# A change to a kernel

A Trainium2 kernel in raw Bass. Each change is traced through the code before it is run; then its result is given, and at the end why.

## The inputs

From the reference program:

~~~python
D_MODEL = 1024
BATCH = 1
SEQ = 2048
DEPTH = 2
DEC_BATCH = 8
DEC_SEQ = 16
PAST_LEN = 256
CHUNK = 64
WINDOW = 128
WINDOW_CHUNKS = WINDOW // CHUNK
N_A_LAYERS = DEPTH // 2
N_B_LAYERS = DEPTH - N_A_LAYERS
A_HEAD_DIM = 64
A_HEADS = D_MODEL // A_HEAD_DIM
A_DECAY_RANK = 64
A_ICLR_RANK = 64
B_HEAD_DIM = 64
B_HEADS = D_MODEL // B_HEAD_DIM
B_KV_HEADS = 4
B_GROUP = B_HEADS // B_KV_HEADS
B_WIDTH = B_HEADS * B_HEAD_DIM
PLE_DIM = 256
DEEPNORM_ALPHA = (2.0 * DEPTH) ** 0.25
DEEPNORM_BETA = (8.0 * DEPTH) ** -0.25
LN_EPS = 1e-5
GN_EPS = 64e-5
NEG_INF = -1e30
kernel_name = "yoco_rwkv7_swa_sink_stream_step"
~~~

The reference program's inputs, by name, type and shape:

~~~text
x_prompt: float32 [1, 2048, 1024]
x_sample: float32 [8, 16, 1024]
p_prompt: float32 [2, 1, 2048, 256]
p_sample: float32 [2, 8, 16, 256]
state_a_shift: float32 [1, 8, 1024]
state_a_wkv: float32 [1, 8, 16, 64, 64]
cache_k: float32 [8, 128, 4, 64]
cache_v: float32 [8, 128, 4, 64]
a_mu: float32 [1, 6, 1024]
a_w_in: float32 [1, 4, 1024, 1024]
a_w0: float32 [1, 1024]
a_w_w1: float32 [1, 1024, 64]
a_w_w2: float32 [1, 64, 1024]
a_a0: float32 [1, 1024]
a_w_a1: float32 [1, 1024, 64]
a_w_a2: float32 [1, 64, 1024]
a_k_k: float32 [1, 1024]
a_k_a: float32 [1, 1024]
a_r_k: float32 [1, 16, 64]
a_gn_g: float32 [1, 1024]
a_gn_b: float32 [1, 1024]
a_w_out: float32 [1, 1024, 1024]
kv_ln_g: float32 [1024]
kv_ln_b: float32 [1024]
w_kv: float32 [1024, 512]
b_w_in: float32 [1, 1024, 2048]
b_sinks: float32 [1, 16]
b_w_out: float32 [1, 1024, 1024]
ln_g: float32 [2, 1024]
ln_b: float32 [2, 1024]
ple_w_proj: float32 [2, 256, 1024]
ple_w_gate: float32 [2, 1024, 1024]
~~~

## The kernel

This version passes the check below. Parts that the changes do not touch are left out, as marked.

~~~python
from contextlib import ExitStack
import concourse.bass as bass
from concourse import mybir
F32 = mybir.dt.float32
F16 = mybir.dt.float16
ALU = mybir.AluOpType
ACT = mybir.ActivationFunctionType
X = mybir.AxisListType.X
P = 128
D = 1024
NB = D // P
HALF = D // 2
HB = NB // 2
# ... lines 14 to 17 left out
PLE = 256
DEC = 8
DSEQ = 16
# ... lines 21 to 24 left out
def wait(eng, sem, value):
    if isinstance(value, int) and value <= 0:
        return
    eng.wait_ge(sem, value)
def tiles(eng, prompt_tiles, step):
    pairs = prompt_tiles // 2
    step(0, 0)
    step(1, 1)
    if pairs > 2:
        with eng.Fori(1, pairs - 1) as p:
            step(p * 2, 0)
            step(p * 2 + 1, 1)
    step(prompt_tiles - 2, 0)
    step(prompt_tiles - 1, 1)
    step(prompt_tiles, 0)
def of_parity(t, par, each):
    return t // 2 * each if isinstance(t, int) else (t - par) * (each // 2)
def is_sample(t, prompt_tiles):
    return isinstance(t, int) and t == prompt_tiles
# ... lines 44 to 51 left out
    def __init__(self, nc, ctx):
        self.all = ctx.enter_context(nc.sbuf_tensor("masks", [P, len(self.NAMES), P], F32))
        self.totals = ctx.enter_context(nc.sbuf_tensor("totals", [P, 2], F32))
        self.seq_rows = ctx.enter_context(nc.sbuf_tensor("seq_rows", [P, DEC], F32))
    def __getitem__(self, name):
        return self.all[:, self.NAMES.index(name), :]
def build_masks(nc, m):
    made = ExitStack()
    with made:
        order = made.enter_context(nc.semaphore("mask_order"))
        made.callback(clear_semaphores, nc, [order])
        block = made.enter_context(nc.Block())
# ... lines 64 to 109 left out
    block = nc.Block()
    with block:
        @block.gpsimd
        def _(pool):
            for s in sems:
                pool.sem_clear(s)
def gemm(nc, out, xT, w, cols, first_wait=None):
    n = w.shape[1]
    for j in range(n):
        last = nc.tensor.matmul(out, xT[:, j, :], w[:, j, cols], start=(j == 0), stop=(j == n - 1))
    return last
# ... lines 121 to 129 left out
        src = x_rows[start:start + P, :] if isinstance(t, int) else x_rows[bass.ds(start, P), :]
        eng.dma_start(dst[:, :], src).then_inc(sem, 16)
SAMPLE_LOADS = 2 + DEC
def phase_a1(nc, m, io, T):
    with ExitStack() as ctx:
        def sb(name, shape):
            return ctx.enter_context(nc.sbuf_tensor("a1_" + name, shape, F32))
        sems = []
        def sem(name):
            sems.append(ctx.enter_context(nc.semaphore("a1_" + name)))
            return sems[-1]
# ... lines 141 to 144 left out
        mu_rows, mu = sb("mu_rows", [6 * NB, P]), sb("mu", [P, 6, NB])
        x, dx = sb("x", [P, D]), sb("dx", [P, D])
        xT, dT = sb("xT", [P, NB, P]), sb("dT", [P, NB, P])
# ... lines 148 to 153 left out
        at, bh, kh, rt = (twice(n) for n in ("at", "bh", "kh", "rt"))
# ... lines 155 to 159 left out
        bank = lambda name: ctx.enter_context(nc.psum_tensor("a1_" + name, [P, 512], F32))
        pzw, pza, pk, pr, pcum, plow, pin, pout = (
            bank(n) for n in ("pzw", "pza", "pk", "pr", "pcum", "plow", "pin", "pout"))
        w_loaded, small_loaded, x_loaded = sem("w_loaded"), sem("small_loaded"), sem("x_loaded")
# ... lines 164 to 179 left out
        out_filled, out_staged = sem("out_filled"), sem("out_staged")
# ... lines 181 to 192 left out
        block = ctx.enter_context(nc.Block())
# ... lines 194 to 233 left out
            def step(t, par_):
                if not is_sample(t, T):
                    load_x(t + 1)
                if not (isinstance(t, int) and t == 0):
                    store_unit(t - 1, 1)
                store_unit(t, 0)
# ... lines 240 to 249 left out
        def _(pe):
            pe.wait_ge(small_loaded, 16 * 7)
            nc.tensor.transpose(plow[:, 0:6 * NB], mu_rows[:, :], m["ident"][0:6 * NB, 0:6 * NB]).then_inc(mu_filled, 1)
            def turn_in(t, g):
# ... lines 254 to 258 left out
                src = x if g % 2 == 0 else dx
# ... lines 260 to 273 left out
            def turn_out(t, h, g):
                u = t * 2 + h
                src, ready = ((kh, kh_ready), (rt, rt_ready), (bh, bh_ready), (at, at_ready))[g]
# ... lines 277 to 339 left out
        def _(act):
# ... lines 341 to 414 left out
        def _(pool):
# ... lines 416 to 441 left out
        def _(dve):
# ... lines 443 to 455 left out
            def unit(t, par_, h):
# ... lines 457 to 494 left out
                wait(dve, out_filled, (u - 1) * 4)
# ... lines 496 to 505 left out
                nc.vector.tensor_tensor(at[h][:, :], kkn[:, :], ee[h][:, :], ALU.mult).then_inc(at_ready, 1)
# ... lines 507 to 513 left out
                nc.vector.memset(dec[h][:, :, :], 1.0).then_inc(ready0, 1)
            make_dx(0)
            dve.wait_ge(mu_ready, 1)
# ... lines 517 to 553 stand in the diff
            return of_parity(t, par_, 32) + (16 * SAMPLE_LOADS if is_sample(t, T) else 32)
        @block.sync
        def _(sp):
            sp.dma_start(mu_rows[:, :], io["a_mu"][0].rearrange("m (j p) -> (m j) p", p=P)).then_inc(mu_loaded, 16)
            def load_x(t, par_):
                wait(sp, in_filled, (t - 1) * 4)
                src = io["x_sample"].rearrange("b i d -> (b i) d") if is_sample(t, T) else io["x_prompt"][0][rows(t), :]
                sp.dma_start(x[par_][:, :], src).then_inc(x_loaded[par_], 16)
                if isinstance(t, int) and t == 0:
                    sp.wait_ge(zero_row, 1)
                load_previous_rows(nc, sp, t, is_sample(t, T), io["x_prompt"][0], io["x_sample"],
                                   io["state_a_shift"], dx[par_], x_loaded[par_])
# ... lines 566 to 576 stand in the diff
                if not is_sample(t, T) and not (isinstance(t, int) and t == T - 1):
                    load_x(t + 2, par_)
                for h in range(2):
                    cols = slice(h * HALF, (h + 1) * HALF)
                    sp.wait_ge(v_ready, t * 2 + (h + 1))
                    sp.dma_start(io["tok_v"][rows(t), cols], v[:, cols]).then_inc(v_stored, 16)
                    sp.wait_ge(gmul_ready, t * 2 + (h + 1))
                    sp.dma_start(io["gate_mul"][rows(t), cols], gmul[:, cols]).then_inc(gmul_stored, 16)
                    sp.wait_ge(gadd_ready, t * 2 + (h + 1))
                    sp.dma_start(io["gate_add"][rows(t), cols], gadd[:, cols]).then_inc(gadd_stored, 16)
            tiles(sp, T, step)
            for stored in (v_stored, gmul_stored, gadd_stored):
                sp.wait_ge(stored, 32 * (T + 1))
        @block.tensor
        def _(pe):
            pe.wait_ge(mu_loaded, 16)
            nc.tensor.transpose(pin[:, 0:6 * NB], mu_rows[:, :], m["ident"][0:6 * NB, 0:6 * NB]).then_inc(mu_filled, 1)
            pe.wait_ge(mu_ready, 1)
            def turn_in(t, par_, grp):
# ... lines 596 to 600 left out
                src = x[par_] if grp % 2 == 0 else dx[par_]
                for i in range(HB):
# ... lines 603 to 621 stand in the diff
            for grp in range(4):
                turn_in(0, 0, grp)
            tiles(pe, T, step)
        @block.scalar
        def _(act):
            act.wait_ge(mu_filled, 1)
            nc.scalar.copy(mu[:, :, :].rearrange("p m j -> p (m j)"), pin[:, 0:6 * NB]).then_inc(mu_ready, 1)
# ... lines 629 to 638 stand in the diff
                    act.wait_ge(v_filled, t * 2 + (h + 1))
                    wait(act, v_stored, t * 32)
                    wait(act, bv_ready, t * 2)
                    nc.scalar.copy(v[:, cols], pv[h][:, :]).then_inc(v_ready, 1)
                    if not is_sample(t, T):
                        take_in(t + 1, 3 if h else 0)
# ... lines 645 to 656 stand in the diff
            def make_dx(t, par_):
                dve.wait_ge(x_loaded[par_], loads_of(t, par_))
                nc.vector.tensor_tensor(dx[par_][:, :], dx[par_][:, :], x[par_][:, :], ALU.subtract).then_inc(dx_ready, 1)
# ... lines 660 to 670 stand in the diff
                for h in range(2):
                    n = t * 2 + (h + 1)
                    cols = slice(h * HALF, (h + 1) * HALF)
# ... lines 674 to 677 left out
                    nc.vector.tensor_tensor(gadd[:, cols].rearrange("p (h n) -> p h n", n=HD),
                                            v[:, cols].rearrange("p (h n) -> p h n", n=HD), b, ALU.mult).then_inc(bv_ready, 1)
                    dve.wait_ge(bv_ready, n)
                    nc.vector.tensor_tensor(gadd[:, cols], gadd[:, cols], par[:, 1, cols], ALU.add).then_inc(sum_ready, 1)
                    if h == 1 and not is_sample(t, T):
# ... lines 683 to 685 left out
                    nc.vector.tensor_tensor(gmul[:, cols], g[:, cols], par[:, 0, cols], ALU.mult).then_inc(gmul_ready, 1)
                    dve.wait_ge(sum_ready, n)
# ... lines 688 to 694 stand in the diff
STAGES = 7
CHAIN_PLAN = [[("x", j) for j in range(4, NB)], [None] * 4 + [("sa", j) for j in range(NB)],
              [None] * 2 + [("o", j) for j in range(4)], [("o", j) for j in range(4, NB)],
              [None] * 4 + [("p", j) for j in range(NB)], [], []]
def phase_a3(nc, m, io, T, sample=False):
    with ExitStack() as ctx:
        pre = "s3_" if sample else "a3_"
        bufs = 1 if sample else 2
        def sb(name, shape, dtype=F32):
            return ctx.enter_context(nc.sbuf_tensor(pre + name, shape, dtype))
        sems = []
        def sem(name):
            sems.append(ctx.enter_context(nc.semaphore(pre + name)))
            return sems[-1]
# ... lines 709 to 717 left out
        tok = sb("tok", [P, 3, D])
        gates = sb("gates", [P, 2, D])
# ... lines 720 to 731 left out
        bank = lambda name: ctx.enter_context(nc.psum_tensor(pre + name, [P, 512], F32))
# ... lines 733 to 747 left out
        out_filled, out_ready, state_stored = sem("out_filled"), sem("out_ready"), sem("state_stored")
# ... lines 749 to 759 left out
        block = ctx.enter_context(nc.Block())
# ... lines 761 to 773 left out
        def _(sp):
# ... lines 775 to 786 left out
            if sample:
                for j in range(NB):
                    for e in range(2):
                        wait(sp, bd_ready[e], j - 1)
                    for b in range(DEC):
                        src = io["state_a_wkv"][0, b, 2 * j:2 * j + 2, :, :].rearrange("e v k -> (e v) k")
# ... lines 793 to 795 left out
            def step(t, par_):
                if has_chain(t):
                    if has_tile(t) and not (isinstance(t, int) and t == steps - 1):
                        sp.wait_ge(o_filled, t)
                        sp.wait_ge(f_ready, t)
                        load_factors(t + 1, 1 - par_)
                    if has_tile(t):
                        sp.wait_ge(p_filled, t)
                        load_tok(t)
                    sp.wait_ge(y_ready, t)
                    sp.dma_start(io["mixed"][rows(t + (tile0 - 1)), :], tmp[:, :]).then_inc(y_stored, 16)
                    if has_tile(t):
                        load_gates(t)
# ... lines 809 to 823 left out
        def _(pe):
# ... lines 825 to 837 left out
            def turn(t, par_):
                for b in range(4):
                    pe.wait_ge(nega_ready, t * 4 + (b + 1))
                    pe.wait_ge(sc_taken, t * SCORE_USES + (NH + b - 1))
                    for i in range(4):
                        last = nc.tensor.transpose(psc[b % 2][:, i * P:(i + 1) * P], sc[par_][:, 4 * b + i, 0, :], m["ident"])
                    last.then_inc(sc_filled, 1)
# ... lines 845 to 993 left out
        def _(act):
# ... lines 995 to 1004 left out
            def take(dst, ready, scale=1.0):
                for i in range(2):
                    nc.scalar.mul(dst[:, i * HALF:(i + 1) * HALF], pch[i][:, :], scale).then_inc(ready, 1)
# ... lines 1008 to 1028 left out
            def step(t, par_):
                parts = ["x", "sa", None, "o", None, "square", "root"] if has_chain(t) else [None] * STAGES
                for l in range(STAGES):
                    if has_tile(t) and l < len(levels):
                        take_tu(t, l)
                    if parts[l]:
                        chain(t, parts[l])
# ... lines 1036 to 1042 left out
        def _(pool):
# ... lines 1044 to 1120 left out
        def _(dve):
# ... lines 1122 to 1182 left out
            def step(t, par_):
# ... lines 1184 to 1188 left out
                parts = [None, None, None, None, "mean", "state", "rstd"] if has_chain(t) else [None] * STAGES
# ... lines 1190 to 1243 left out
    phase_a3(nc, m, io, T, sample=True)
class Uses:
    def __init__(self, order, full=2):
        self.order, self.full = order, full
        self.n = len(order(full))
        assert self.n % 2 == 0
# ... lines 1250 to 1261 left out
class Norm:
    def __init__(self, nc, sb, sem, name, gain, bias):
        self.nc, self.gain, self.bias = nc, gain, bias
        self.stats, self.mv, self.rstd = sb(name + "_stats", [P, 2, 6]), sb(name + "_mv", [P, 2]), sb(name + "_rstd", [P, 1])
        self.pause = sb(name + "_pause", [P, 1])
        self.stats_ready, self.mv_ready, self.var_ready = sem(name + "_stats"), sem(name + "_mv"), sem(name + "_var")
        self.std_ready, self.rstd_ready = sem(name + "_std"), sem(name + "_rstd")
        self.scaled_ready, self.gained_ready, self.done_ready = sem(name + "_scaled"), sem(name + "_gained"), sem(name + "_done")
    def statistics(self, dve, buf, n):
        nc = self.nc
        for h in range(2):
            nc.vector.bn_stats(self.stats[:, h, :], buf[:, h * HALF:(h + 1) * HALF]).then_inc(self.stats_ready, 1)
# ... lines 1274 to 1278 left out
    def root(self, act, n):
        act.wait_ge(self.var_ready, n + 1)
        self.nc.scalar.activation(self.rstd[:, :], self.rstd[:, :], ACT.Sqrt).then_inc(self.std_ready, 1)
    def scale(self, dve, dst, src, n):
# ... lines 1283 to 1286 left out
        nc.vector.tensor_scalar(dst, src, self.mv[:, 0:1], self.rstd[:, 0:1], ALU.subtract, ALU.mult).then_inc(self.scaled_ready, 1)
    def apply(self, pool, buf, n):
# ... lines 1289 to 1292 left out
        nc.gpsimd.tensor_tensor(buf, buf, self.bias, ALU.add).then_inc(self.done_ready, 1)
def phase_out(nc, m, io, T, layer):
    shared = layer == 0
# ... lines 1296 to 1318 stand in the diff
        out_filled, z_ready = sem("out_filled"), sem("z_ready")
        gate_filled, sig_ready, proj_filled, u_ready, x1_ready = (
            sem(n) for n in ("gate_filled", "sig_ready", "proj_filled", "u_ready", "x1_ready"))
        kv_filled, kv_ready, kv_stored = sem("kv_filled"), sem("kv_ready"), sem("kv_stored")
        x1_stored = [sem(f"x1_stored{i}") for i in range(2)]
        norm = Norm(nc, sb, sem, "ln", par[:, 0, :], par[:, 1, :])
        kv_norm = Norm(nc, sb, sem, "kvln", par[:, 2, :], par[:, 3, :])
        def has(t):
            return not isinstance(t, int) or 0 <= t <= T
# ... lines 1328 to 1339 stand in the diff
        def _(sp):
            def load_y(t, par_):
                sp.dma_start(y[par_][:, :], source[rows(t), :]).then_inc(y_loaded[par_], 16)
            def load_xp(t, par_):
                sample = is_sample(t, T)
                src = (io["x1"][rows(t), :] if not shared else io["x_sample"].rearrange("b i d -> (b i) d") if sample
                       else io["x_prompt"][0][rows(t), :])
                sp.dma_start(x[par_][:, :], src).then_inc(xp_loaded[par_], 16)
# ... lines 1348 to 1365 stand in the diff
                    load_y(t + 2, par_)
                if has(t - 1) and not (isinstance(t, int) and t == 0):
                    if has(t + 1):
                        sp.wait_ge(turn_filled, turned(t, "p1"))
                        load_xp(t + 1, 1 - par_)
                    sp.wait_ge(x1_ready, t)
                    dst = (io["x1"][rows(t - 1), :] if shared else io["y_sample"].rearrange("b i d -> (b i) d")
                           if is_sample(t - 1, T) else io["y_prompt"][0][rows(t - 1), :])
                    sp.dma_start(dst, z[1 - par_][:, :]).then_inc(x1_stored[1 - par_], 16)
                if has_kv(t - 2):
                    sp.wait_ge(kv_ready, t - 1)
                    sp.dma_start(io["kv"][rows(t - 2), :], kv[:, :]).then_inc(kv_stored, 16)
                    if isinstance(t, int) and t in (T + 1, T + 2):
                        for i, name in enumerate(("prompt_k", "prompt_v") if t == T + 1 else ("sample_k", "sample_v")):
                            dst = io[name].rearrange("a b h d -> (a b) (h d)")
                            sp.dma_start(dst, kv[:, i * 256:(i + 1) * 256]).then_inc(kv_stored, 16)
            iterations(sp, T, step)
            if shared:
                sp.wait_ge(kv_stored, 16 * (T + 1) + 64)
            sp.wait_ge(x1_stored[0], 16 * (T // 2 + 1))
            sp.wait_ge(x1_stored[1], 16 * (T // 2))
        @block.tensor
        def _(pe):
            def turn(src, n, i, value):
                wait(pe, turn_taken, value - 2)
                for k in range(n):
                    j = i * n + k
# ... lines 1393 to 1437 stand in the diff
            iterations(pe, T, step)
        @block.scalar
# ... lines 1440 to 1476 stand in the diff
                if has_kv(t - 1):
                    kv_norm.apply(pool, c[:, :], t - 1)
# ... lines 1479 to 1485 stand in the diff
                    if shared:
                        wait(dve, kv_norm.scaled_ready, t - 1)
                    for h in range(2):
                        cols = slice(h * HALF, (h + 1) * HALF)
                        dve.wait_ge(out_filled, t * 2 + (h + 1))
                        nc.vector.scalar_tensor_tensor(out=z[par_][:, cols], in0=x[par_][:, cols], scalar=ALPHA,
                                                       in1=pout[h][:, :], op0=ALU.mult, op1=ALU.add).then_inc(z_ready, 1)
# ... lines 1493 to 1504 stand in the diff
                if has_kv(t - 1):
                    dve.wait_ge(x1_ready, t)
# ... lines 1507 to 1512 stand in the diff
def phase_out_b(nc, m, io, T):
    phase_out(nc, m, io, T, 1)
PAIRS = NH // 2
# ... lines 1516 to 1519 left out
def attention_constants():
# ... lines 1521 to 1524 left out
    row = np.arange(P)
    head = (row // DSEQ * 2)[:, None, None] + np.arange(2)[None, :, None]
    dist = np.abs((row % DSEQ)[:, None, None] + P - np.arange(KEYS)[None, None, :])
    bias = (-np.array(SLOPES)[head] * dist).astype(np.float32)
    return {"near": near, "sample_bias": np.ascontiguousarray(bias)}
def phase_b(nc, m, io, T):
    with ExitStack() as ctx:
        def sb(name, shape):
            return ctx.enter_context(nc.sbuf_tensor("b_" + name, shape, F32))
        sems = []
        def sem(name):
            sems.append(ctx.enter_context(nc.semaphore("b_" + name)))
            return sems[-1]
# ... lines 1538 to 1546 left out
        s, pT = twice("s", [P, 2, 2 * P]), twice("pT", [P, 4, P])
# ... lines 1548 to 1552 left out
        bank = lambda name: ctx.enter_context(nc.psum_tensor("b_" + name, [P, 512], F32))
        ps, pturn, po = ([bank(f"{n}{i}") for i in range(2)] for n in ("ps", "pturn", "po"))
        pq, pg = bank("pq"), bank("pg")
        w_loaded, const_loaded, x_loaded, k_loaded, v_loaded = (
# ... lines 1557 to 1559 left out
        turn_filled, turn_taken = sem("turn_filled"), sem("turn_taken")
        q_filled, q_ready, gate_filled, th_ready, gate_ready = (
# ... lines 1562 to 1584 left out
        FIRST = 6
        def turned(t, what):
            if isinstance(t, int) and t < 0:
                return {"x1": FIRST, "k1": 4}[what]
            return turns.before(t, what) + (FIRST + 1)
        ctx.callback(clear_semaphores, nc, sems)
        block = ctx.enter_context(nc.Block())
        @block.sync
        def _(sp):
# ... lines 1594 to 1601 left out
            wv = io["b_w_in"][0].rearrange("(j p) n -> p j n", p=P)
# ... lines 1603 to 1646 left out
        def _(pe):
            def turn(i, pieces, value):
                wait(pe, turn_taken, value - 2)
                for src, n, col in pieces:
                    last = nc.tensor.transpose(pturn[i][0:src.shape[1], col:col + n], src, m["ident"][0:n, 0:n])
                last.then_inc(turn_filled, 1)
# ... lines 1653 to 1781 left out
        def _(act):
            def take(i, pieces, value):
                act.wait_ge(turn_filled, value)
                for dst, src in pieces:
                    last = nc.scalar.copy(dst, src)
                last.then_inc(turn_taken, 1)
# ... lines 1788 to 1945 left out
    T = seq // P
# ... lines 1947 to 1957 left out
    arrays, io = {}, {}
# ... lines 1959 to 1961 left out
        io[name] = nc.dram_tensor("in_" + name, a.shape, mybir.dt.from_np(a.dtype), kind="ExternalInput").ap()
    for name, a in attention_constants().items():
        arrays["in_" + name] = a
        io[name] = nc.dram_tensor("in_" + name, a.shape, F32, kind="ExternalInput").ap()
    seq = inputs["x_prompt"].shape[1]
    outs = outputs_of(seq)
    for name, shape in outs:
        io[name] = nc.dram_tensor("out_" + name, shape, F32, kind="ExternalOutput").ap()
    for name, shape in scratch_of(seq + P):
        io[name] = nc.dram_tensor(name, shape, F32).ap()
# ... lines 1972 to 1974 left out
~~~

## The check

Each version is built for the chip and then run in the instruction-level simulator with its race detector on. The run must end, and the outputs must be finite and agree with the reference within bounds. A version can fail by a data race, a semaphore race, a deadlock, NaN or inf, wrong values, a read of memory that it has not written, or a refusal by the build. The simulator fills memory that was never written with NaN and refuses most reads of bytes that still belong to an earlier tile.

## Change 1, to the kernel above

~~~diff
--- before.py
+++ after.py
@@ -517,37 +517,79 @@
             mix_rk(0, 0)
             dve.wait_ge(w_loaded, 16 * 7)
             tiles(dve, T, lambda t, par_: (unit(t, par_, 0), unit(t, par_, 1)))
+FP22 = mybir.dt.float32r
+BF16 = mybir.dt.bfloat16
+def gemm_of_parts(nc, out, x, w, cols):
+    (high, low, rough), (w_high, w_low) = x, w
+    n = w_high.shape[1]
+    for j in range(n):
+        nc.tensor.matmul(out, high[:, j, :], w_high[:, j, cols], start=(j == 0), stop=False)
+        nc.tensor.matmul(out, low[:, j, :], w_high[:, j, cols], start=False, stop=False)
+        last = nc.tensor.matmul(out, rough[:, j, :], w_low[:, j, cols], start=False, stop=(j == n - 1))
+    return last
+class WeightCuts:
+    PIECES = HB
+    def __init__(self, nc, sem, parts, room):
+        self.nc, self.parts, self.room = nc, parts, room
+        self.loaded = [sem(f"piece_loaded{i}") for i in range(len(room))]
+        self.high_ready, self.low_ready = sem("cut_high"), sem("cut_low")
+    def pieces(self, i):
+        src, high, low, cols = self.parts[i]
+        for k in range(self.PIECES):
+            n, at = i * self.PIECES + k, slice(2 * k, 2 * k + 2)
+            room = self.room[n % len(self.room)][:, :].rearrange("p (j c) -> p j c", j=2)
+            yield n, src[:, at, cols], high[:, at, cols], low[:, at, cols], room
+    def load(self, sp, i):
+        for n, src, _, _, room in self.pieces(i):
+            wait(sp, self.low_ready, n - len(self.room) + 1)
+            sp.dma_start(room, src).then_inc(self.loaded[n % len(self.room)], 16)
+    def take_high(self, act, i):
+        for n, _, high, _, room in self.pieces(i):
+            act.wait_ge(self.loaded[n % len(self.room)], 16 * (n // len(self.room) + 1))
+            self.nc.scalar.copy(high, room).then_inc(self.high_ready, 1)
+    def take_low(self, dve, i):
+        for n, _, high, low, room in self.pieces(i):
+            dve.wait_ge(self.high_ready, n + 1)
+            self.nc.vector.tensor_tensor(low, room, high.bitcast(F32), ALU.subtract).then_inc(self.low_ready, 1)
+    def wait_for(self, eng, i):
+        eng.wait_ge(self.low_ready, (i + 1) * self.PIECES)
 def phase_a2(nc, m, io, T):
     with ExitStack() as ctx:
-        def sb(name, shape):
-            return ctx.enter_context(nc.sbuf_tensor("a2_" + name, shape, F32))
+        def sb(name, shape, dtype=F32):
+            return ctx.enter_context(nc.sbuf_tensor("a2_" + name, shape, dtype))
         sems = []
         def sem(name):
             sems.append(ctx.enter_context(nc.semaphore("a2_" + name)))
             return sems[-1]
-        wv, wg = sb("wv", [P, NB, D]), sb("wg", [P, NB, D])
+        wv, wg = sb("wv", [P, NB, D], FP22), sb("wg", [P, NB, D], FP22)
+        wv_low, wg_low = sb("wv_low", [P, NB, D], BF16), sb("wg_low", [P, NB, D], BF16)
         par = sb("par", [P, 2, D])
         mu_rows, mu = sb("mu_rows", [6 * NB, P]), sb("mu", [P, 6, NB])
         x = [sb(f"x{i}", [P, D]) for i in range(2)]
         dx = [sb(f"dx{i}", [P, D]) for i in range(2)]
         xT, dT = sb("xT", [P, NB, P]), sb("dT", [P, NB, P])
-        mix_v = [sb(f"mix_v{i}", [P, NB, P]) for i in range(2)]
-        mix_g = [sb(f"mix_g{i}", [P, NB, P]) for i in range(2)]
+        whole = sb("whole", [P, NB, P])
+        mix_v, mix_g = ([(sb(f"{n}_high{i}", [P, NB, P], FP22), sb(f"{n}_low{i}", [P, NB, P], FP22), sb(f"{n}_rough{i}", [P, NB, P], BF16))
+                         for i in range(2)] for n in ("mix_v", "mix_g"))
         bonus = [sb(f"bonus{i}", [P, NH]) for i in range(2)]
         v, g, gmul, gadd = (sb(n, [P, D]) for n in ("v", "g", "gmul", "gadd"))
         bank = lambda name: ctx.enter_context(nc.psum_tensor("a2_" + name, [P, 512], F32))
         pv, pg, pin = [bank("pv0"), bank("pv1")], [bank("pg0"), bank("pg1")], bank("pin")
-        w_loaded, mu_loaded, par_loaded = sem("w_loaded"), sem("mu_loaded"), sem("par_loaded")
+        mu_loaded, par_loaded = sem("mu_loaded"), sem("par_loaded")
         x_loaded = [sem(f"x_loaded{i}") for i in range(2)]
         bonus_loaded = [sem(f"bonus_loaded{i}") for i in range(2)]
         zero_row = sem("zero_row")
         mu_filled, mu_ready, dx_ready = sem("mu_filled"), sem("mu_ready"), sem("dx_ready")
         in_filled, in_taken = sem("in_filled"), sem("in_taken")
-        mixv_ready, mixg_ready = sem("mixv_ready"), sem("mixg_ready")
+        mix_ready, high_ready, low_ready, rough_ready = (sem(n) for n in ("mix_ready", "mix_high", "mix_low", "mix_rough"))
         v_filled, g_filled = sem("v_filled"), sem("g_filled")
         v_ready, g_ready = sem("v_ready"), sem("g_ready")
         gmul_ready, gadd_ready, bv_ready, sum_ready = (sem(n) for n in ("gmul_ready", "gadd_ready", "bv_ready", "sum_ready"))
         v_stored, gmul_stored, gadd_stored = sem("v_stored"), sem("gmul_stored"), sem("gadd_stored")
+        halves = [slice(h * HALF, (h + 1) * HALF) for h in range(2)]
+        blocks = lambda w: w.rearrange("(j p) n -> p j n", p=P)
+        cuts = WeightCuts(nc, sem, [(blocks(io["a_w_in"][0, i]), w, w_low, halves[h]) for h in range(2)
+                                    for i, w, w_low in ((2, wv, wv_low), (3, wg, wg_low))], (gmul, gadd, v, g))
         ctx.callback(clear_semaphores, nc, sems)
         block = ctx.enter_context(nc.Block())
         def loads_of(t, par_):
@@ -566,11 +608,10 @@
                 wait(sp, gadd_ready, (t - 1) * 2)
                 sp.dma_start(bonus[par_][:, :], io["bonus"][rows(t), :]).then_inc(bonus_loaded[par_], 16)
             load_x(0, 0)
-            for src, dst in ((io["a_w_in"][0, 2], wv), (io["a_w_in"][0, 3], wg)):
-                for h in range(2):
-                    cols = slice(h * HALF, (h + 1) * HALF)
-                    sp.dma_start(dst[:, :, cols], src.rearrange("(j p) n -> p j n", p=P)[:, :, cols]).then_inc(w_loaded, 16)
+            cuts.load(sp, 0)
             load_x(1, 1)
+            for i in range(1, 4):
+                cuts.load(sp, i)
             for i, name in enumerate(("a_gn_g", "a_gn_b")):
                 sp.dma_start(par[:, i, :], io[name].to_broadcast([P, D])).then_inc(par_loaded, 16)
             def step(t, par_):
@@ -603,19 +644,24 @@
                     j = (grp // 2) * HB + i
                     last = nc.tensor.transpose(pin[:, i * P:(i + 1) * P], src[:, j * P:(j + 1) * P], m["ident"])
                 last.then_inc(in_filled, 1)
+            def wait_for_mix(t, i):
+                pe.wait_ge(low_ready, t * 2 + (i + 1))
+                pe.wait_ge(rough_ready, t * 2 + (i + 1))
             def step(t, par_):
                 for h in range(2):
                     cols = slice(h * HALF, (h + 1) * HALF)
                     if isinstance(t, int) and t == 0:
-                        pe.wait_ge(w_loaded, 16 * 4)
-                    pe.wait_ge(mixv_ready, t + 1)
+                        cuts.wait_for(pe, 2 * h)
+                    wait_for_mix(t, 0)
                     wait(pe, v_ready, t * 2 - (1 - h))
-                    gemm(nc, pv[h][:, :], mix_v[par_], wv, cols).then_inc(v_filled, 1)
+                    gemm_of_parts(nc, pv[h][:, :], mix_v[par_], (wv, wv_low), cols).then_inc(v_filled, 1)
                     if not is_sample(t, T):
                         turn_in(t + 1, 1 - par_, 3 if h else 0)
-                    pe.wait_ge(mixg_ready, t + 1)
+                    if isinstance(t, int) and t == 0:
+                        cuts.wait_for(pe, 2 * h + 1)
+                    wait_for_mix(t, 1)
                     wait(pe, g_ready, t * 2 - (1 - h))
-                    gemm(nc, pg[h][:, :], mix_g[par_], wg, cols).then_inc(g_filled, 1)
+                    gemm_of_parts(nc, pg[h][:, :], mix_g[par_], (wg, wg_low), cols).then_inc(g_filled, 1)
                     if not is_sample(t, T) and h == 0:
                         turn_in(t + 1, 1 - par_, 1)
                         turn_in(t + 1, 1 - par_, 2)
@@ -629,10 +675,16 @@
             def take_in(t, grp):
                 act.wait_ge(in_filled, t * 4 + (grp + 1))
                 if grp == 0:
-                    wait(act, mixg_ready, t)
+                    wait(act, mix_ready, t * 2)
                 dst = xT if grp % 2 == 0 else dT
                 half = slice((grp // 2) * HB, (grp // 2 + 1) * HB)
                 nc.scalar.copy(dst[:, half, :].rearrange("p j t -> p (j t)"), pin[:, :]).then_inc(in_taken, 1)
+            def high_and_rough(t, par_):
+                for i, mix in enumerate((mix_v, mix_g)):
+                    act.wait_ge(mix_ready, t * 2 + (i + 1))
+                    nc.scalar.copy(mix[par_][0][:, :, :], whole[:, :, :]).then_inc(high_ready, 1)
+                    act.wait_ge(high_ready, t * 2 + (i + 1))
+                    nc.scalar.copy(mix[par_][2][:, :, :], mix[par_][0][:, :, :].bitcast(F32)).then_inc(rough_ready, 1)
             def step(t, par_):
                 for h in range(2):
                     cols = slice(h * HALF, (h + 1) * HALF)
@@ -645,12 +697,27 @@
                     act.wait_ge(g_filled, t * 2 + (h + 1))
                     wait(act, gadd_ready, t * 2)
                     nc.scalar.activation(g[:, cols], pg[h][:, :], ACT.Silu).then_inc(g_ready, 1)
+                    if not is_sample(t, T) and h == 1:
+                        high_and_rough(t + 1, 1 - par_)
                     if not is_sample(t, T) and h == 0:
                         take_in(t + 1, 1)
                         take_in(t + 1, 2)
             for grp in range(4):
                 take_in(0, grp)
+            cuts.take_high(act, 0)
+            high_and_rough(0, 0)
+            for i in range(1, 4):
+                cuts.take_high(act, i)
+            cuts.wait_for(act, 3)
             tiles(act, T, step)
+        @block.gpsimd
+        def _(pool):
+            def step(t, par_):
+                for i, mix in enumerate((mix_v, mix_g)):
+                    high, low, _ = mix[par_]
+                    pool.wait_ge(high_ready, t * 2 + (i + 1))
+                    nc.gpsimd.tensor_tensor(low[:, :, :], whole[:, :, :], high[:, :, :].bitcast(F32), ALU.subtract).then_inc(low_ready, 1)
+            tiles(pool, T, step)
         @block.vector
         def _(dve):
             nc.vector.memset(dx[0][0:1, :], 0.0).then_inc(zero_row, 1)
@@ -660,11 +727,12 @@
             def mixes(t, par_):
                 dve.wait_ge(in_taken, t * 4 + 4)
                 wait(dve, g_filled, t * 2 - 2)
-                for dst, row, ready in ((mix_v[par_], 3, mixv_ready), (mix_g[par_], 5, mixg_ready)):
+                for i, row in enumerate((3, 5)):
+                    wait(dve, low_ready, t * 2 + i)
                     for j in range(NB):
-                        last = nc.vector.scalar_tensor_tensor(out=dst[:, j, :], in0=dT[:, j, :], scalar=mu[:, row, j:j + 1],
+                        last = nc.vector.scalar_tensor_tensor(out=whole[:, j, :], in0=dT[:, j, :], scalar=mu[:, row, j:j + 1],
                                                               in1=xT[:, j, :], op0=ALU.mult, op1=ALU.add)
-                    last.then_inc(ready, 1)
+                    last.then_inc(mix_ready, 1)
             def step(t, par_):
                 if not is_sample(t, T):
                     make_dx(t + 1, 1 - par_)
@@ -688,7 +756,11 @@
                     nc.vector.tensor_tensor(gadd[:, cols], gadd[:, cols], g[:, cols], ALU.mult).then_inc(gadd_ready, 1)
             make_dx(0, 0)
             dve.wait_ge(mu_ready, 1)
+            cuts.take_low(dve, 0)
             mixes(0, 0)
+            for i in range(1, 4):
+                cuts.take_low(dve, i)
+            cuts.wait_for(dve, 3)
             dve.wait_ge(par_loaded, 32)
             tiles(dve, T, step)
 SCORE_USES = NH + 4
@@ -1296,23 +1368,35 @@
     source = io["mixed" if shared else "gated"]
     w_out_src = io["a_w_out" if shared else "b_w_out"][0]
     with ExitStack() as ctx:
-        def sb(name, shape):
-            return ctx.enter_context(nc.sbuf_tensor(f"out{layer}_" + name, shape, F32))
+        def sb(name, shape, dtype=F32):
+            return ctx.enter_context(nc.sbuf_tensor(f"out{layer}_" + name, shape, dtype))
         sems = []
         def sem(name):
             sems.append(ctx.enter_context(nc.semaphore(f"out{layer}_" + name)))
             return sems[-1]
-        w_out, w_gate, w_kv = sb("w_out", [P, NB, D]), sb("w_gate", [P, NB, D]), sb("w_kv", [P, NB, HALF])
+        w_out = sb("w_out", [P, NB, D], FP22)
+        w_out_low = sb("w_out_low", [P, NB, D], BF16)
+        gate_cut = not shared
+        w_gate = sb("w_gate", [P, NB, D], FP22 if gate_cut else F32)
+        if gate_cut:
+            w_gate_low = sb("w_gate_low", [P, NB, D], BF16)
+        if shared:
+            w_kv, cT, kv = sb("w_kv", [P, NB, HALF]), sb("cT", [P, NB, P]), sb("kv", [P, HALF])
         w_proj = sb("w_proj", [P, PLE // P, D])
         par = sb("par", [P, 4, D])
         x, y, z = ([sb(f"{n}{i}", [P, D]) for i in range(2)] for n in ("x", "y", "z"))
         p = [sb(f"p{i}", [P, PLE]) for i in range(2)]
-        yT, zT, cT, pT = sb("yT", [P, NB, P]), sb("zT", [P, NB, P]), sb("cT", [P, NB, P]), sb("pT", [P, PLE // P, P])
-        sig, c, kv = sb("sig", [P, D]), sb("c", [P, D]), sb("kv", [P, HALF])
+        cut = lambda name: (sb(name + "_high", [P, NB, P], FP22), sb(name + "_low", [P, NB, P], FP22), sb(name + "_rough", [P, NB, P], BF16))
+        yT = cut("yT")
+        zT = cut("zT") if gate_cut else sb("zT", [P, NB, P])
+        pT = sb("pT", [P, PLE // P, P])
+        sig, c = sb("sig", [P, D]), sb("c", [P, D])
         bank = lambda name: ctx.enter_context(nc.psum_tensor(f"out{layer}_" + name, [P, 512], F32))
         pout, pgate, pturn = ([bank(f"{n}{i}") for i in range(2)] for n in ("pout", "pgate", "pturn"))
         pproj, pkv = bank("pproj"), bank("pkv")
-        out_w_loaded, w_loaded = sem("out_w_loaded"), sem("w_loaded")
+        gate_w_loaded = [sem(f"gate_w_loaded{i}") for i in range(2)]
+        w_loaded = sem("w_loaded")
+        y_high, y_rough, z_high, z_rough = (sem(n) for n in ("y_high", "y_rough", "z_high", "z_rough"))
         y_loaded = [sem(f"y_loaded{i}") for i in range(2)]
         xp_loaded = [sem(f"xp_loaded{i}") for i in range(2)]
         turn_filled, turn_taken = sem("turn_filled"), sem("turn_taken")
@@ -1328,12 +1412,17 @@
         def has_kv(t):
             return shared and has(t)
         def order(t):
-            return ((["c0", "c1"] if has_kv(t - 2) else []) + (["z0", "z1", "p0", "p1"] if has(t - 1) else [])
+            return ((["z0", "z1", "p0", "p1"] if has(t - 1) else []) + (["c0", "c1"] if has_kv(t - 2) else [])
                     + (["y0", "y1"] if has(t + 1) else []))
         turns = Uses(order)
         FIRST = 2
         def turned(t, what):
             return turns.before(t, what) + (FIRST + 1)
+        halves = [slice(h * HALF, (h + 1) * HALF) for h in range(2)]
+        blocks = lambda w: w.rearrange("(j p) n -> p j n", p=P)
+        cuts = WeightCuts(nc, sem, [(blocks(w_out_src), w_out, w_out_low, halves[h]) for h in range(2)]
+                          + ([(blocks(io["ple_w_gate"][layer]), w_gate, w_gate_low, halves[h]) for h in range(2)] if gate_cut else []),
+                          (sig, c, z[1]))
         ctx.callback(clear_semaphores, nc, sems)
         block = ctx.enter_context(nc.Block())
         @block.sync
@@ -1348,18 +1437,21 @@
                 src = io["p_sample"][layer].rearrange("b i d -> (b i) d") if sample else io["p_prompt"][layer, 0][rows(t), :]
                 sp.dma_start(p[par_][:, :], src).then_inc(xp_loaded[par_], 16)
             load_y(0, 0)
-            blocks = lambda w: w.rearrange("(j p) n -> p j n", p=P)
             for h in range(2):
-                cols = slice(h * HALF, (h + 1) * HALF)
-                sp.dma_start(w_out[:, :, cols], blocks(w_out_src)[:, :, cols]).then_inc(out_w_loaded, 16)
+                cuts.load(sp, h)
             load_xp(0, 0)
             load_y(1, 1)
             load_xp(1, 1)
             for i, v in enumerate((io["ln_g"][layer:layer + 1, :], io["ln_b"][layer:layer + 1, :], io["kv_ln_g"].unsqueeze(0), io["kv_ln_b"].unsqueeze(0))):
                 sp.dma_start(par[:, i, :], v.to_broadcast([P, D])).then_inc(w_loaded, 16)
-            sp.dma_start(w_gate[:, :, :], blocks(io["ple_w_gate"][layer])).then_inc(w_loaded, 16)
+            for h in range(2):
+                if gate_cut:
+                    cuts.load(sp, 2 + h)
+                    continue
+                sp.dma_start(w_gate[:, :, halves[h]], blocks(io["ple_w_gate"][layer])[:, :, halves[h]]).then_inc(gate_w_loaded[h], 16)
             sp.dma_start(w_proj[:, :, :], blocks(io["ple_w_proj"][layer])).then_inc(w_loaded, 16)
-            sp.dma_start(w_kv[:, :, :], blocks(io["w_kv"])).then_inc(w_loaded, 16)
+            if shared:
+                sp.dma_start(w_kv[:, :, :], blocks(io["w_kv"])).then_inc(w_loaded, 16)
             def step(t, par_):
                 if has(t + 2):
                     wait(sp, turn_filled, FIRST if isinstance(t, int) and t == 0 else turned(t - 1, "y1"))
@@ -1393,45 +1485,54 @@
                     last = nc.tensor.transpose(pturn[i][:, k * P:(k + 1) * P], src[:, j * P:(j + 1) * P], m["ident"])
                 last.then_inc(turn_filled, 1)
             def step(t, par_):
-                for h in range(2):
-                    if has(t):
-                        if h == 0:
-                            pe.wait_ge(turn_taken, FIRST if isinstance(t, int) and t == 0 else turned(t - 1, "y1"))
-                        if isinstance(t, int) and t == 0:
-                            pe.wait_ge(out_w_loaded, 16 * 2)
-                        wait(pe, z_ready, t * 2 - (1 - h))
-                        gemm(nc, pout[h][:, :], yT, w_out, slice(h * HALF, (h + 1) * HALF)).then_inc(out_filled, 1)
-                if has_kv(t - 2):
-                    pe.wait_ge(kv_norm.done_ready, t - 1)
-                    for i in range(2):
-                        turn(c, HB, i, turned(t, f"c{i}"))
-                if isinstance(t, int) and t == 1:
-                    pe.wait_ge(w_loaded, 16 * 7)
                 if has(t - 1):
                     pe.wait_ge(norm.done_ready, t)
                     for i in range(2):
                         turn(z[1 - par_], HB, i, turned(t, f"z{i}"))
-                if has_kv(t - 2):
-                    pe.wait_ge(turn_taken, turned(t, "c1"))
-                    wait(pe, kv_ready, t - 2)
-                    gemm(nc, pkv[:, :], cT, w_kv, slice(0, HALF)).then_inc(kv_filled, 1)
+                for h in range(2):
+                    if has(t):
+                        if isinstance(t, int) and t == 0:
+                            cuts.wait_for(pe, h)
+                        pe.wait_ge(turn_taken, FIRST if isinstance(t, int) and t == 0 else turned(t - 1, "y1"))
+                        pe.wait_ge(y_rough, t + 1)
+                        wait(pe, z_ready, t * 2 - (1 - h))
+                        gemm_of_parts(nc, pout[h][:, :], yT, (w_out, w_out_low), halves[h]).then_inc(out_filled, 1)
                 if has(t - 1):
                     pe.wait_ge(xp_loaded[1 - par_], of_parity(t - 1, 1 - par_, 32) + 32)
                     for i in range(2):
                         turn(p[1 - par_], 1, i, turned(t, f"p{i}"))
                 for h in range(2):
                     cols = slice(h * HALF, (h + 1) * HALF)
+                    if isinstance(t, int) and t == 1:
+                        if gate_cut:
+                            cuts.wait_for(pe, 2 + h)
+                        else:
+                            pe.wait_ge(gate_w_loaded[h], 16)
+                        pe.wait_ge(w_loaded, 16 * (6 if shared else 5))
                     if has(t - 1):
                         pe.wait_ge(turn_taken, turned(t, "z1"))
                         wait(pe, sig_ready, t * 2 - (3 - h))
-                        gemm(nc, pgate[h][:, :], zT, w_gate, cols).then_inc(gate_filled, 1)
+                        if gate_cut:
+                            pe.wait_ge(z_rough, t)
+                            last = gemm_of_parts(nc, pgate[h][:, :], zT, (w_gate, w_gate_low), cols)
+                        else:
+                            last = gemm(nc, pgate[h][:, :], zT, w_gate, cols)
+                        last.then_inc(gate_filled, 1)
                         pe.wait_ge(turn_taken, turned(t, "p1"))
                         wait(pe, u_ready, t * 2 - (2 - h))
                         gemm(nc, pproj[:, :], pT, w_proj, cols).then_inc(proj_filled, 1)
+                    if has_kv(t - 2) and h == 0:
+                        pe.wait_ge(kv_norm.done_ready, t - 1)
+                        for i in range(2):
+                            turn(c, HB, i, turned(t, f"c{i}"))
                     if has(t + 1) and h == 0:
                         pe.wait_ge(y_loaded[1 - par_], of_parity(t + 1, 1 - par_, 16) + 16)
                         for i in range(2):
                             turn(y[1 - par_], HB, i, turned(t, f"y{i}"))
+                if has_kv(t - 2):
+                    pe.wait_ge(turn_taken, turned(t, "c1"))
+                    wait(pe, kv_ready, t - 2)
+                    gemm(nc, pkv[:, :], cT, w_kv, slice(0, HALF)).then_inc(kv_filled, 1)
             pe.wait_ge(y_loaded[0], 16)
             for i in range(2):
                 turn(y[0], HB, i, i + 1)
@@ -1440,37 +1541,58 @@
         def _(act):
             def take(dst, i, n, value):
                 act.wait_ge(turn_filled, value)
+                wait(act, turn_taken, value - 1)
                 nc.scalar.copy(dst[:, i * n:(i + 1) * n, :].rearrange("p j t -> p (j t)"), pturn[i][:, 0:n * P]).then_inc(turn_taken, 1)
+            def take_high(parts, i, value, ready):
+                act.wait_ge(turn_filled, value)
+                nc.scalar.copy(parts[0][:, i * HB:(i + 1) * HB, :].rearrange("p j t -> p (j t)"), pturn[i][:, :]).then_inc(ready, 1)
+            def rough(parts, high, ready, n):
+                act.wait_ge(high, n * 2)
+                nc.scalar.copy(parts[2][:, :, :], parts[0][:, :, :].bitcast(F32)).then_inc(ready, 1)
             def step(t, par_):
-                for name, dst, n, here in (("c", cT, HB, has_kv(t - 2)), ("z", zT, HB, has(t - 1))):
-                    if here:
-                        for i in range(2):
-                            take(dst, i, n, turned(t, f"{name}{i}"))
-                if has_kv(t - 2):
-                    act.wait_ge(kv_filled, t - 1)
-                    wait(act, kv_stored, t * 16 - 32 + (32 if is_sample(t - 2, T) else 0))
-                    nc.scalar.copy(kv[:, :], pkv[:, :]).then_inc(kv_ready, 1)
+                if has(t - 1):
+                    for i in range(2):
+                        if gate_cut:
+                            take_high(zT, i, turned(t, f"z{i}"), z_high)
+                        else:
+                            take(zT, i, HB, turned(t, f"z{i}"))
+                    if gate_cut:
+                        rough(zT, z_high, z_rough, t)
+                if has(t):
+                    norm.root(act, t)
+                if isinstance(t, int) and t == 0 and gate_cut:
+                    for i in (2, 3):
+                        cuts.take_high(act, i)
                 if has(t - 1):
                     for i in range(2):
                         take(pT, i, 1, turned(t, f"p{i}"))
-                if has(t):
-                    norm.root(act, t)
                 for h in range(2):
                     if has(t - 1):
                         act.wait_ge(gate_filled, t * 2 - (1 - h))
                         wait(act, x1_ready, t - 1)
                         nc.scalar.activation(sig[:, h * HALF:(h + 1) * HALF], pgate[h][:, :], ACT.Sigmoid).then_inc(sig_ready, 1)
+                    if has_kv(t - 2) and h == 0:
+                        for i in range(2):
+                            take(cT, i, HB, turned(t, f"c{i}"))
                     if has(t + 1) and h == 0:
                         for i in range(2):
-                            take(yT, i, HB, turned(t, f"y{i}"))
+                            take_high(yT, i, turned(t, f"y{i}"), y_high)
+                        rough(yT, y_high, y_rough, t + 2)
                 if has_kv(t - 1):
                     kv_norm.root(act, t - 1)
+                if has_kv(t - 2):
+                    act.wait_ge(kv_filled, t - 1)
+                    wait(act, kv_stored, t * 16 - 32 + (32 if is_sample(t - 2, T) else 0))
+                    nc.scalar.copy(kv[:, :], pkv[:, :]).then_inc(kv_ready, 1)
             for i in range(2):
-                take(yT, i, HB, i + 1)
+                take_high(yT, i, i + 1, y_high)
+            rough(yT, y_high, y_rough, 1)
+            for h in range(2):
+                cuts.take_high(act, h)
             iterations(act, T, step)
         @block.gpsimd
         def _(pool):
-            pool.wait_ge(w_loaded, 16 * 7)
+            pool.wait_ge(w_loaded, 16 * (6 if shared else 5))
             def step(t, par_):
                 if has(t):
                     norm.apply(pool, z[par_][:, :], t)
@@ -1479,7 +1601,16 @@
             iterations(pool, T, step)
         @block.vector
         def _(dve):
+            def take_low(parts, value, high, n):
+                for i in range(2):
+                    dst = parts[1][:, i * HB:(i + 1) * HB, :].rearrange("p j t -> p (j t)")
+                    taken = parts[0][:, i * HB:(i + 1) * HB, :].rearrange("p j t -> p (j t)").bitcast(F32)
+                    dve.wait_ge(high, n * 2 - (1 - i))
+                    wait(dve, turn_taken, value + (i - 2))
+                    nc.vector.tensor_tensor(dst, pturn[i][:, :], taken, ALU.subtract).then_inc(turn_taken, 1)
             def step(t, par_):
+                if has(t - 1) and gate_cut:
+                    take_low(zT, turned(t, "z1"), z_high, t)
                 if has(t):
                     dve.wait_ge(xp_loaded[par_], of_parity(t, par_, 32) + 32)
                     wait(dve, x1_stored[par_], of_parity(t, par_, 16))
@@ -1493,12 +1624,21 @@
                     dve.wait_ge(z_ready, t * 2 + 2)
                     norm.statistics(dve, z[par_], t)
                     norm.scale(dve, z[par_][:, :], z[par_][:, :], t)
+                if isinstance(t, int) and t == 0 and gate_cut:
+                    for i in (2, 3):
+                        cuts.take_low(dve, i)
+                    cuts.wait_for(dve, 3)
                 if has(t - 1):
                     for h in range(2):
                         cols = slice(h * HALF, (h + 1) * HALF)
                         dve.wait_ge(proj_filled, t * 2 - (1 - h))
                         dve.wait_ge(sig_ready, t * 2 - (1 - h))
                         nc.vector.tensor_tensor(sig[:, cols], sig[:, cols], pproj[:, :], ALU.mult).then_inc(u_ready, 1)
+                        if h == 0 and has(t + 1):
+                            take_low(yT, turned(t, "y1"), y_high, t + 2)
+                elif has(t + 1):
+                    take_low(yT, turned(t, "y1"), y_high, t + 2)
+                if has(t - 1):
                     dve.wait_ge(u_ready, t * 2)
                     zb = z[1 - par_]
                     nc.vector.tensor_tensor(zb[:, :], zb[:, :], sig[:, :], ALU.add).then_inc(x1_ready, 1)
@@ -1507,6 +1647,9 @@
                     kv_norm.statistics(dve, zb, t - 1)
                     wait(dve, turn_filled, turned(t, "c1") if has_kv(t - 2) else 0)
                     kv_norm.scale(dve, c[:, :], zb[:, :], t - 1)
+            take_low(yT, FIRST, y_high, 1)
+            for h in range(2):
+                cuts.take_low(dve, h)
             iterations(dve, T, step)
 def phase_out_a(nc, m, io, T):
     phase_out(nc, m, io, T, 0)
~~~

### Trace

1. Hunks in order.
 - New: `FP22`, `BF16`, `gemm_of_parts` (three matmuls per block into one bank) and `WeightCuts` (stage a weight piece in a room, copy its high part on ScalarE, subtract for the low part on VectorE).
 - a2 buffers: FP22 `wv`/`wg`, BF16 lows, `whole`, triples for `mix_v`/`mix_g`. Semaphores `mix_ready`, `mix_high`, `mix_low`, `mix_rough`. Rooms `gmul, gadd, v, g`.
 - a2 sync, tensor, scalar, a new gpsimd body, and vector: `cuts` calls and the mix split.
 - out buffers: cut `w_out` and `yT`; for layer 1 also cut `w_gate` and `zT`. Order of `Uses` becomes z, p, c, y. Rooms `sig, c, z[1]`.
 - out sync, tensor, scalar, gpsimd and vector: changed loads, waits and takes, with the steps reordered on tensor and scalar. `turn_taken` is now raised by two engines.

2. Does SBUF hold a2? Bytes per partition: `wv`+`wg` 65536, lows 32768, `par` 8192, x and dx 16384, xT and dT 8192, `whole` 4096, four triples of 10240 = 40960, four row buffers 16384, mu and bonus about 830. The sum is about 193340, or 189 KiB. The Trainium skill's SBUF page gives about 208 KiB usable. The masks cost 512 bytes a name, and the 19 KiB left holds over 35 names. Phase out, layer 1: 48+48+8+16+24+2+10+10+1+8 = 175 KiB. Layer 0: 32+16+32+16+4+2+8+16+24+2+10+4+1+8 = 175 KiB. Both fit. Banks are 5 and 8, unchanged.

3. Are the operands legal? A room `[P, 1024]` viewed as `[P, 2, 512]` matches `high[:, 2k:2k+2, cols]`. Each matmul pairs equal dtypes: FP22 with FP22, BF16 with BF16, and the output is one fp32 bank of 512 columns. `start` is set only at j == 0 on the first of the three, `stop` only on the last. GpSimd's subtract reads `whole` and `high`, both SBUF. VectorE's `take_low` has one PSUM input, `pturn[i]`, and one SBUF input. These close.

4. Are rooms reused safely? In a2, piece 4 waits `low_ready - n + ...`: `n - len(self.room) + 1` = 1, which is piece 0's subtract. That subtract waited `high_ready` ≥ 1, so ScalarE's read is finished too. `loaded[0]` carries pieces 0, 4, 8, 12 with waits 16, 32, 48, 64. Piece 4's DMA is issued only after piece 0's wait was met, so one DMA is in flight per semaphore, as the skill's DMA page demands. With 3 rooms in phase out, piece 3 waits 1: the same.

5. Does the a2 prologue stall? Sync issues pieces 0–3, then `load_x(1, 1)`, then waits for lows. VectorE runs `make_dx`, `take_low` part 0, `mixes(0,0)`, then parts 1–3. ScalarE runs `take_in` four times, high of part 0, `high_and_rough(0,0)`, then parts 1–3. `mixes` writes `whole` (`mix_ready` 1), then waits mix `low_ready` ≥ 1. ScalarE's high (1) lets GpSimd subtract (1); the second mix follows. No loop.
 Parts are v-h0, g-h0, v-h1, g-h1; tensor waits `2 * h` and `2 * h + 1`, which match. `act` and `dve` both wait for all 16 lows before `step` can write a room.

6. Can a2's steady state lock? The exact place of `mixes(t+1)` is in the left-out lines 683–685, apparently in the h == 1 branch before `gmul`. There VectorE would wait, for i = 1, on low 2t+3. That needs ScalarE's `high_and_rough(t+1)`, after Silu of h = 1. That Silu needs `g_filled` 2t+2 and `gadd_ready` 2t, i.e. all of tile t-1 only. Tensor's g gemm at h = 1 needs tile t's rough and low, both earlier. So ScalarE arrives without later VectorE work.
 `whole` is rewritten only after low 2t+i, and `take_in` grp 0 waits `mix_ready` 2t. `mix[par_]` is overwritten after `g_filled` ≥ 2t-2, tile t-2's last reader. All close.

7. Is `turn_taken` raised by two engines without an order? `take` has `wait(act, turn_taken, value - 1)`. In `take_low`, with value = y1's number, i = 0 waits value-2 and i = 1 waits value-1, which are exactly each turn's predecessor. At the start, FIRST = 2: waits 0 and 1, raising 1 and 2. At t = 0, y0 and y1 are 3 and 4. At t = 1, z 5 and 6, p 7 and 8, y 9 and 10. At t = 2 in layer 0: z 11, 12; p 13, 14; c 15, 16; y 17, 18. Every increment waits for the one below it, so no wait is met by a different increment.

8. Does the order list match tensor's program order? Z turns, out gemms, p turns, gate and projection h0, c turns, y turns, h1, kv gemm. It does, and ScalarE takes z, p, c, y. At t = T there is no y; at T+1 z, p, c; at T+2 only c, issued in the h == 0 branch outside `has(t-1)`. VectorE's `elif has(t + 1)` covers t = 0 only.

9. Is `yT` overwritten while read? New y turns follow both out gemms on TensorE, where the skill's TensorE page says matmuls complete in program order. `take_high` waits `turn_filled`; rough and low wait `y_high`. `pout` for tile t waits `turn_taken` of y1 (low) and `y_rough` ≥ t+1. Counts: the prologue gives `y_high` 2 and `y_rough` 1; step t uses n = t+2. `zT` uses n = t, from 1. PSUM: VectorE reads `pturn[0]` only after ScalarE's high of it, while ScalarE reads `pturn[1]`. Different banks, so no collision.

10. Can the phase-out waits cycle? Layer 1, t = 0: sync stalls in parts 2–3 (piece 15 waits low 13). VectorE reaches them after `norm.scale` of tile 0, which needs x and y, issued earlier. ScalarE does `norm.root` first, then the highs. GpSimd waits for `w_loaded` 80, whose last DMA follows the cuts; nothing printed before the cuts on VectorE needs GpSimd. The inner lines of `scale` are left out.
 Later: VectorE's `take_low(zT)` needs only z turns, which need tile t-1's norm. ScalarE's root(t) needs out gemm t, which precedes p turns. VectorE's y low sits between u h0 and h1; ScalarE issues sig h0, c, y high in that order, and tensor's h1 projection needs only u h0. No cycle.

11. Is `sig` written while still a room? In layer 1, tensor's h = 0 gate gemm at t = 1 waits for part 2 only, and pieces 12 and 15 lie in `sig`. However ScalarE first does `take(pT, ...)`, which waits for z1's `turn_taken`, raised by VectorE at t = 1 after `cuts.wait_for(dve, 3)`. That closes. In layer 0 all 8 pieces precede the t = 0, h = 1 out gemm. `z[1]` is first written by VectorE at t = 1, after waits that cover its own subtracts: `cuts.wait_for(dve, 3)` in layer 1, `out_filled` ≥ 2 in layer 0.

12. Counts of loads: shared 4 + `w_proj` + `w_kv` = 6, else 5, as the two waits state. `load_xp(t + 1)` waits for p1, which follows `norm.done_ready` ≥ t, so x and p are free.

13. No fault was found. The riskiest new access is the pair of engines draining `pturn` under one counter, closed by `wait(act, turn_taken, value - 1)` and `wait(dve, turn_taken, value + (i - 2))`. Residual risk lies in the left-out lines and in builder rules for float32r. The three-part product keeps high, low and rough terms, dropping only second-order rounding, so values should hold. The forecast is a pass.

Verdict before the run: it passes the check (chance of passing: 80 in 100).

### Result

The version passed the check.

## Why change 1 passed

A near version failed with a data race:

~~~text
RaceCondition: Single-core race (core 0)
WRITE(a2_v) without proper synchronization with prior op READ(a2_v) which is DVE instruction #838, but this WRITE is only synchronized with DVE instructions through #835.
Prior Instruction I-5295 : DVE TensorTensor wait:S[a2_cut_high]>=15 out=[dt.bfloat16@a2_wg_low_set+4608:[[8192, 128], [1024, 2], [1, 512]]] in=[dt.float32@a2_v_set:[[1024, 128], [1, 1024]], dt.float32@a2_wg_set+4608:[[8192, 128], [1024, 2], [1, 512]]] op=AluOpType.subtract  update:S[a2_cut_low]++1
[cut]
~~~

From that version to this one:

~~~diff
--- before.py
+++ after.py
@@ -709,4 +709,5 @@
             for i in range(1, 4):
                 cuts.take_high(act, i)
+            cuts.wait_for(act, 3)
             tiles(act, T, step)
         @block.gpsimd
~~~

The rooms of the weight cut are live buffers: `(gmul, gadd, v, g)`. ScalarE later writes two of them, `v` and `g`, in `step`; before that VectorE's `take_low` reads them as staging. The first `nc.scalar.copy(v[:, cols], pv[h][:, :])` waits for `v_filled` ≥ 1. For that, TensorE has waited, of the weight cut, only for part 0 (`cuts.wait_for(pe, 2 * h)`, 4 lows), and `v_stored` and `bv_ready` wait for nothing at t = 0. The line that keeps it right is `cuts.wait_for(act, 3)`: `cut_low` ≥ 16 before `tiles(act, T, step)`.

The near version lacks exactly that line. Its message names a read of `a2_v` waiting `a2_cut_high` ≥ 15, so piece 14, and 14 % 4 = 2 is `v`. Its output offset 4608 = 4·1024 + 512 is `wg_low`, blocks 4 and 5, second half: part 3, k = 2.

Without the line, the newest subtract known to ScalarE comes through piece 15's load, which waited 15 − 4 + 1 = 12 lows, pieces 0 to 11. Piece 11 is three subtracts before piece 14, as #835 is before #838. The writer is not named; likely it is that copy into `v`.

The rule, that a staging room may be rewritten only once the writing engine is synchronized with the room's last read, comes from the message and the code.

On a chip. No chip run of this version is shown, and a pass in the simulator leaves that open.

The trace in hindsight. The forecast was right. Step 5 decided it: "`act` and `dve` both wait for all 16 lows before `step` can write a room", which is 4 parts × 4 pieces; step 13 ranked the `pturn` counter above it.

Step 6 says "i.e. all of tile t-1 only": `gadd_ready` 2t is tile t-1's, but `g_filled` 2t+2 is tile t's own second gemm. Step 10 says "needs only z turns", but `take_low` also waits `z_high` and `turn_taken`; and "needs only u h0", but that projection also waits `turned(t, "p1")`. Step 11's "waits for part 2 only" holds for the cut waits alone: that gate gemm also waits for z1's `turn_taken`, which VectorE raises after all 16 lows. Those conclusions stand.

Steps 6 and 10 rested on left-out lines of the vector step and `scale`. The pass settles their deadlock doubts, and the space, float32r and accuracy doubts of steps 2, 3 and 13, for the check only.

To carry over. When a change stages data in buffers that the main loop later writes, check for each engine that writes one that it waits for the last staged read, not just for the load or the part its own input needed.
